# A change to a kernel

A Trainium2 kernel in Tile. Each change is traced through the code before it is run; then its result is given, and at the end why.

## The inputs

From the reference program:

~~~python
D_MODEL = 1024
BATCH = 1
SEQ = 512
DEPTH = 2
GRID_W = 64
CTX_LEN = 256
HEAD_DIM = 64
N_Q_HEADS = 8
N_KV_HEADS = 2
ATTN_WIDTH = N_Q_HEADS * HEAD_DIM
KV_WIDTH = 2 * N_KV_HEADS * HEAD_DIM
CONV_CH = D_MODEL - ATTN_WIDTH
CONF_K = 31
ROPE_AXIS_DIM = HEAD_DIM // 2
ROPE_THETA = 10000.0
Q_BLOCK = 128
EVEN_IN = ATTN_WIDTH + KV_WIDTH + 2 * CONV_CH
SC_K = 3
N_EXPERTS = 16
EC_CAPACITY = 2
EXPERT_FF = 1024
N_MOD = 6
EPS = 1e-6
N_EVEN = (DEPTH + 1) // 2
N_ODD = DEPTH // 2
kernel_name = "hybrid_attn_conformer_shortconv_ec_moe_dit"
_drawn_inputs = setup_inputs
def setup_inputs(seed: int = 0) -> dict:
    key = jax.random.key(seed)
    ks = iter(jax.random.split(key, 32))
    def nrm(shape, s):
        return jax.random.normal(next(ks), shape, jnp.float32) * s
    def gain(shape):
        return 1.0 + nrm(shape, 0.1)
    L, D, E, F = DEPTH, D_MODEL, N_EXPERTS, EXPERT_FF
    return {
        "x": nrm((BATCH, SEQ, D), 1.0),
        "c": nrm((BATCH, D), 1.0),
        "ctx": nrm((BATCH, CTX_LEN, D), 1.0),
        "c_ctx": nrm((D,), 1.0),
        "ada_w": nrm((L, D, N_MOD * D), 0.5 * D ** -0.5),
        "ada_b": nrm((L, N_MOD * D), 0.1),
        "norm1_g": gain((L, D)),
        "norm2_g": gain((L, D)),
        "ev_w_in": nrm((N_EVEN, D, EVEN_IN), D ** -0.5),
        "ev_q_g": gain((N_EVEN, HEAD_DIM)),
        "ev_k_g": gain((N_EVEN, HEAD_DIM)),
        "ev_conv_w": nrm((N_EVEN, CONF_K, CONV_CH), CONF_K ** -0.5),
        "ev_conv_b": nrm((N_EVEN, CONV_CH), 0.02),
        "ev_ln_g": gain((N_EVEN, CONV_CH)),
        "ev_ln_b": nrm((N_EVEN, CONV_CH), 0.02),
        "ev_w_out": nrm((N_EVEN, ATTN_WIDTH + CONV_CH, D), (ATTN_WIDTH + CONV_CH) ** -0.5),
        "sc_w_in": nrm((N_ODD, D, 3 * D), D ** -0.5),
        "sc_conv_w": nrm((N_ODD, SC_K, D), SC_K ** -0.5),
        "sc_w_out": nrm((N_ODD, D, D), D ** -0.5),
        "moe_w_r": nrm((L, D, E), D ** -0.5),
        "moe_w_gate": nrm((L, E, D, F), D ** -0.5),
        "moe_w_up": nrm((L, E, D, F), D ** -0.5),
        "moe_w_down": nrm((L, E, F, D), F ** -0.5),
        "final_g": gain((D,)),
    }
def setup_inputs(seed=0):
    import zlib
    import numpy as np
    out = dict(_drawn_inputs(seed))
    spreads = {}
    factors = {'ctx': 5.438,
     'ev_q_g': 8.0,
     'ev_k_g': 8.0,
     'ev_conv_b': 8.0,
     'ev_ln_g': 2.944,
     'ev_ln_b': 8.0}
    for name, (base, spread) in spreads.items():
        noise = np.random.default_rng([zlib.crc32(name.encode()), seed]).standard_normal(out[name].shape)
        drawn = base * np.exp(spread * noise) if base else spread * noise
        out[name] = jnp.asarray(drawn.astype(out[name].dtype))
    for name, factor in factors.items():
        out[name] = (out[name] * factor).astype(out[name].dtype)
    return out
~~~

## The kernel

This version passes the check below. Parts that the changes do not touch are left out, as marked.

~~~python
from contextlib import ExitStack
import concourse.bass as bass
import concourse.tile as tile
from concourse import mybir
from concourse.masks import make_identity
from concourse._compat import with_exitstack
F32 = mybir.dt.float32
BF16 = mybir.dt.bfloat16
F32R = mybir.dt.float32r
I32 = mybir.dt.int32
U32 = mybir.dt.uint32
AF = mybir.ActivationFunctionType
OP = mybir.AluOpType
AX = mybir.AxisListType
D = 1024
S = 512
KD = D // 128
NT = S // 128
NCTX = 2
NE = 16
EPS = 1e-6
TAPS = 31
GATE = (1, 3, 9, 13)
SCHED = {"order": (
    "sp1 fl0 sp2 Lkv cx fl1 fl2 sp3 u1 cf0 cf1 cf2 Lq0 rt tp0.0 tp0.1 tp0.2 tp0.3 tp0.4 tp0.5 fl3 sp4 u2 "
    "u3 fl4 cf3 cf4 cf5 tp0.6 sp5 tp0.7 tp0.8 Lu1 tp0.9 tp0.10 tp0.11 tp0.12 tp0.13 tp0.14 sp6 fl5 cf7 "
    "cf6 u4 Lg1 tp0.15 tp1.0 sp7 u5 ks kp kr0 tp1.1 tp1.2 tp1.3 tp1.4 fl6 sp8 u6 Lq1 tp1.5 tp1.6 tp1.7 "
    "tp1.8 tp1.9 fl7 tp1.10 kr1 sp9 u7 kh0 kh1 kh2 qs0 qp00 qp01 tp1.11 tp1.12 tp1.13 tp1.14 fl8 fl9 sp10 "
    "kf1 qp03 u8 tp1.15 kh4 kh5 kf0 kf2 kh3 qh00 qh01 qp02 sp11 u9 fl10 kf3 kf4 kf5 qf00 tp2.0 tp2.1 "
    "tp2.2 tp2.3 sp12 u10 qf01 qh02 sc000 rd000 tp2.4 sp13 qh03 tp2.5 tp2.6 fl11 tp2.7 qf02 u11 qf03 "
    "sc001 rd001 sc002 rd002 qs1 tp2.8 fl12 sc003 u12 rd003 sc010 rd010 sc011 rd011 qp10 qp11 tp2.9 "
    "tp2.10 qh10 u13 fl13 qh11 sc012 rd012 sc013 rd013 mn0 mr0 qp12 tp2.11 tp2.12 tp2.13 sc100 rd100 st0 "
    "ex0 st1 ex1 sc101 rd101 sc102 rd102 sc103 rd103 sc110 qp13 rd110 st2 sc111 rd111 pv0 qf10 qf11 st3 "
    "ex2 ad1 st4 tp2.14 tp2.15 qh12 ex3 sc112 rd112 qh13 tp3.0 tp3.1 pv1 pv2 ad2 qf12 fl14 fl15 ex4 sc113 "
    "tp3.2 rd113 ad3 pv3 qf13 st5 ex5 mn1 mr1 sc200 rd200 pv4 st6 ex6 ad4 pv5 ad5 tp3.3 sc201 rd201 sc202 "
    "rd202 st7 ex7 sc203 fl16 fl17 rd203 sc210 rd210 sc211 rd211 tp3.4 pv6 tp3.5 tp3.6 fl18 st8 ex8 sm0 "
    "ad7 fl19 tp3.7 st9 ex9 no0 sc212 rd212 st10 ad8 fl20 ex10 sc213 ad9 tp3.8 fl21 st11 ex11 rd213 mn2 "
    "sc300 rd300 pv7 pv8 pv9 pv10 mr2 st12 st13 st14 ad10 ex12 pv11 ad11 tp3.9 tp3.10 tp3.11 tp3.12 "
    "tp3.13 tp3.14 tp3.15 ln0 ex13 sc301 rd301 sc302 rd302 sc303 rd303 sc310 rd310 sc311 rd311 ln1 ex14 "
    "sm1 pv12 ln2 pv13 no1 ad13 st15 st16 ex15 sc312 rd312 pv14 ad14 ln3 ex16 sc313 rd313 pv15 ad15 ln4 "
    "st17 ex17 mn3 mr3 pv16 ad16 ln5 st18 ex18 g2 pv17 ad17 st19 ex19 rs lw0 lw1 pv18 ws0 st20 ln6 ws1 "
    "ex20 sm2 pv19 pv20 ad19 ln7 ln8 st21 ex21 no2 ad20 st22 ex22 ad21 ln9 ln10 ln11 st23 pv21 pv22 ad22 "
    "ex23 lt0 lt1 lt2 pv23 ad23 fl22 fl23 lt3 "
).split()}
@with_exitstack
def backbone(ctx, tc, x, c, cx, c_ctx, ada_w, ada_b, norm1_g, norm2_g, ev_w_in, ev_q_g, ev_k_g,
             ev_conv_w, ev_conv_b, ev_ln_g, ev_ln_b, ev_w_out, sc_w_in, sc_conv_w, sc_w_out,
             moe_w_r, moe_w_gate, moe_w_up, moe_w_down, final_g, rope_cos, rope_sin, out):
    nc = tc.nc
    pe, act, dve, pool = nc.tensor, nc.scalar, nc.vector, nc.gpsimd
    ctx.enter_context(tc.manual_schedule())
    keep = ctx.enter_context(tc.tile_pool(name="keep", bufs=1))
    ringp = ctx.enter_context(tc.tile_pool(name="ringp", bufs=5))
    bigp = ctx.enter_context(tc.tile_pool(name="bigp", bufs=9))
    wp = ctx.enter_context(tc.tile_pool(name="wp", bufs=3))
    tp = ctx.enter_context(tc.tile_pool(name="tp", bufs=11))
    pp = ctx.enter_context(tc.tile_pool(name="pp", bufs=5))
    sp = ctx.enter_context(tc.tile_pool(name="sp", bufs=4))
    psum = ctx.enter_context(tc.tile_pool(name="psum", bufs=1, space=bass.MemoryType.PSUM))
    cnt = [0]
    def nm(p):
        cnt[0] += 1
        return f"{p}{cnt[0]}"
    def T(shape, dt=F32):
        return tp.tile(shape, dt, tag="t", name=nm("t"))
    def BIG(shape, dt=F32):
        return bigp.tile(shape, dt, tag="big", name=nm("big"))
    def W(shape, dt=F32):
        return wp.tile(shape, dt, tag="w", name=nm("w"))
    def P3(shape, dt=F32):
        return pp.tile(shape, dt, tag="p", name=nm("p"))
    def C4(shape, dt=F32):
        return tp.tile(shape, dt, tag="t", name=nm("t"))
    def RING(shape):
        return ringp.tile(shape, F32, tag="ring", name=nm("ring"))
    slots = [0]
    def SLOT(shape):
        i = slots[0]
        slots[0] += 1
        j = (i if i < 2 else i - 2 if i < 17 else i - 4) % 15
        return BIG(shape) if i in (17, 18) or j >= 8 else RING(shape) if j < 5 else W(shape)
    def PA(shape):
        return psum.tile(shape, F32, tag="pa", name=nm("pa"), bufs=2)
    def PB(shape):
        return psum.tile(shape, F32, tag="pb", name=nm("pb"), bufs=4)
    def SM(shape, dt=F32, tag="sm", bufs=14):
        return sp.tile(shape, dt, tag=tag, name=nm("sm"), bufs=bufs)
    def K(shape, name, dt=F32):
        return keep.tile(shape, dt, tag=name, name=name)
    def bcast_rows(src, n):
        return bass.AP(tensor=src.tensor, offset=src.offset, ap=[[0, 128], [1, n]])
    early = RING([128, 2048])
    used = [0]
    def EARLY(*dims):
        n = 1
        for d in dims:
            n *= d
        a = early[:, used[0]:used[0] + n]
        used[0] += n
        if len(dims) == 1:
            return a
        names = "abc"[:len(dims)]
        return a.rearrange(f"p ({' '.join(names)}) -> p {' '.join(names)}", **dict(zip(names, dims)))
# ... lines 104 to 132 left out
    make_identity(nc, ident)
    ones = K([128, 128], "ones")
    dve.memset(ones, 1.0)
    sel = K([128, 2], "sel")
    dve.memset(sel, 0.0)
# ... lines 138 to 140 left out
    iota = K([128, 128], "iota")
    pool.iota(iota, pattern=[[1, 128]], base=0, channel_multiplier=0, allow_small_or_imprecise_dtypes=True)
    pidx = K([128, 1], "pidx")
    pool.iota(pidx, pattern=[[0, 1]], base=0, channel_multiplier=1, allow_small_or_imprecise_dtypes=True)
    tri = K([128, 128], "tri", BF16)
    dve.tensor_scalar(tri, iota, pidx, None, op0=OP.is_ge)
    ones16 = K([128, 128], "ones16", BF16)
    dve.memset(ones16, 1.0)
    def vec_T(src, n, dst):
        p = PB([128, 128])
        pe.transpose(p[:, 0:n], src[0:n, :], ident[0:n, 0:n])
        dve.tensor_copy(dst, p[:, 0:n])
        return dst
# ... lines 154 to 163 left out
    def ada_finish(l, r, ps):
        st = T([128, 4, 128])
        act.copy(st, ps.rearrange("p (a b) -> p a b", b=128))
        pt = PB([128, 4, 4, 32])
        for cb in range(4):
            pe.transpose(pt[:, cb], st[:, cb, :], ident)
        for b in range(2 if l == 0 and r == 0 else 1):
            dve.tensor_tensor(
                mT[l][b][:, r * 16:(r + 1) * 16].rearrange("p (g a) -> p a g", a=4),
                pt[:, :, :, b],
                vaT[:, l * 48 + r * 16:l * 48 + (r + 1) * 16].rearrange("p (g a) -> p a g", a=4),
                op=OP.add)
    def ada_chunk(l, r, k):
        w = RING([128, 2048])
        nc.sync.dma_start(w, ada_w[l, k * 128:(k + 1) * 128, r * 2048:(r + 1) * 2048])
        return w
    def ada_vec_steps(l, rounds):
        for r in rounds:
# ... lines 182 to 193 left out
            for g in range(4):
                pe.matmul(ps[32 * g:32 * g + 32, :], ones[:, 0:32], acc[g], start=True, stop=True,
                          tile_position=(0, 32 * g))
            ada_finish(l, r, ps)
# ... lines 198 to 213 left out
    def mod_scale(l, b, g0, s0, name):
        a = K([128, KD], name)
        dve.scalar_tensor_tensor(a, mT[l][b][:, s0 * 8:s0 * 8 + 8], 1.0, vaT[:, g0:g0 + 8],
                                 op0=OP.add, op1=OP.mult)
        return a
    def diag4(col):
        dg = T([128, 4, 128])
        dve.tensor_tensor(dg, ident[:, None, :].to_broadcast([128, 4, 128]),
                          col[:, :, None].to_broadcast([128, 4, 128]), op=OP.mult)
        return dg
    def diag_rows(dg):
        p = PB([128, 512])
        pe.matmul(p, ones, dg.rearrange("p a b -> p (a b)"), start=True, stop=True)
        return p
    def row_bcast(col, dst):
        for half in range(2):
            act.copy(dst[half], diag_rows(diag4(col[:, half * 4:half * 4 + 4])))
    def gate_steps(l, G2):
        dg = [diag4(mT[l][0][:, 16 + half * 4:20 + half * 4]) for half in range(2)]
        yield
        for half in range(2):
            G2.append(C4([128, 512]))
            act.copy(G2[half], diag_rows(dg[half]))
        yield
    def router_steps(l, got):
        a2 = mod_scale(l, 0, 112 + l * 8, 4, f"a2_{l}")
        sh2 = mT[l][0][:, 24:32]
        for k in range(KD):
            pool.tensor_scalar(wra[:, k, 0:NE], wr[:, l, k], a2[:, k:k + 1], None, op0=OP.mult)
        wb = T([128, KD, NE])
        dve.tensor_tensor(wb, wr[:, l], sh2[:, :, None].to_broadcast([128, KD, NE]), op=OP.mult)
        ws = SM([128, NE])
        dve.tensor_reduce(ws, wb.rearrange("p k e -> p e k"), axis=AX.X, op=OP.add)
        yield
        pc = PB([128, NE])
        pe.matmul(pc, ones, ws, start=True, stop=True)
        cb = SM([128, NE])
        dve.tensor_copy(cb, pc)
        got += [a2, sh2, cb]
        yield
# ... lines 254 to 262 left out
        for _ in range(3):
# ... lines 264 to 268 left out
    def newton(v, ss, inv, n):
        got = []
        for _ in newton_steps(v, ss, inv, n, got):
            pass
        return got[0]
    def sum_squares(tiles):
        ss = SM([128, len(tiles)])
        for i, a in enumerate(tiles):
            junk = PA([128, D])
            act.activation(junk, a, AF.Square, accum_out=ss[:, i:i + 1])
        return ss
    def rstd_steps(ss, n, got):
        yield from newton_steps(SM([128, n], tag=f"nt{n}", bufs=4), ss, 1.0 / D, n, got)
    def halves_rstd_steps(ss, tiles, got):
        n = len(tiles)
        s2 = SM([128, n])
        ts_ = slice(tiles[0], tiles[0] + n)
        dve.tensor_tensor(s2, ss[:, 0, ts_], ss[:, 1, ts_], op=OP.add)
        yield from rstd_steps(s2, n, got)
    def diag_of(rstd, dg):
        n = rstd.shape[1]
        dve.tensor_tensor(dg[:, 0:n], ident[:, None, :].to_broadcast([128, n, 128]),
                          rstd[:, :, None].to_broadcast([128, n, 128]), op=OP.mult)
    def rstd_diag(tiles, dg):
        n = len(tiles)
        diag_of(newton(SM([128, n], tag=f"nt{n}", bufs=4), sum_squares(tiles), 1.0 / D, n), dg)
        return dg
    def split(hi, lo, src):
        act.copy(hi, src)
        pool.tensor_tensor(lo, src, hi.bitcast(F32), op=OP.subtract)
    def flip(xr, dg, n, k, p, t0=0):
        for t in range(t0, n):
            pe.matmul(p[:, t * 128:(t + 1) * 128], xr[t][:, k * 128:(k + 1) * 128], dg[:, t], start=True, stop=True)
        return p
    def modulate(src, a, sh, hi, lo, hook=None, ks=range(KD), lag=2):
        for k in ks:
            p = src(k)
            f = T([128, p.shape[1]])
            act.activation(f, p, AF.Identity, scale=a[:, k:k + 1], bias=sh[:, k:k + 1])
            dve.tensor_copy(hi(k), f)
            (pool if k % 2 else dve).tensor_tensor(lo(k), f, hi(k).bitcast(F32), op=OP.subtract)
            if hook and k >= lag:
                hook(k - lag)
        if hook:
            for k in range(KD - lag, KD):
                hook(k)
    def mm3(o, terms, first=True, last=True):
        n = len(terms)
        for i, (ah, al, bh, bl) in enumerate(terms):
            pe.matmul(o, ah, bh, start=first and i == 0, stop=False)
            pe.matmul(o, ah, bl, start=False, stop=False)
            pe.matmul(o, al, bh, start=False, stop=last and i == n - 1)
    def load_piece(src, c0, slot=None):
        w = (slot or RING)([128, KD, 256])
        nc.sync.dma_start(w, src[:, c0:c0 + 256].rearrange("(k p) n -> p k n", p=128))
        return w
    def split_cols(w, j):
        hl = W([128, 2, KD, 128], F32R)
        split(hl[:, 0], hl[:, 1], w[:, :, j * 128:(j + 1) * 128])
        return hl[:, 0], hl[:, 1]
    def split_rows(w, kh):
        hl = W([128, 2, 4, 256], F32R)
        split(hl[:, 0], hl[:, 1], w[:, kh * 4:(kh + 1) * 4, :])
        return hl[:, 0], hl[:, 1]
    def run_units(units, ahead=2, done=None):
        done = done or {}
        for i in range(min(ahead, len(units))):
            if i not in done:
                done[i] = units[i][0]()
        for i, (_, run) in enumerate(units):
            if i + ahead < len(units):
                done[i + ahead] = units[i + ahead][0]()
            run(done.pop(i))
    def chan_mm(p, w, Hh, Hl, mid=None):
        for kh in range(2):
            mm3(p, [(w[0][:, k], w[1][:, k], Hh[k], Hl[k]) for k in range(kh * 4, kh * 4 + 4)],
                first=(kh == 0), last=(kh == 1))
            if kh == 0 and mid:
                mid()
    def tok_mm(p, w, kh, Zh, Zl, n, first, last):
        for k in range(4):
            for t in range(n):
                ts_ = slice(t * 128, (t + 1) * 128)
                z = kh * 4 + k
                mm3(p[:, t], [(Zh[z][:, ts_], Zl[z][:, ts_], w[0][:, k], w[1][:, k])],
                    first=(first and k == 0 and t % 2 == 0), last=(last and k == 3 and t % 2 == 1))
    dg0 = rstd_diag(h, T([128, NT, 128]))
    xT = [BIG([128, 4, S]) for _ in range(2)]
    for i, _ in enumerate(ada_steps([(0, 0, k) for k in range(KD)], 0)):
        for k in {3: (0, 1), 4: (2, 3), 5: (4, 5), 6: (6, 7)}.get(i, ()):
            (act.copy if k % 2 else dve.tensor_copy)(xT[k // 4][:, k % 4], flip(h, dg0, NT, k, PB([128, S])))
    adas = ada_steps([(0, r, k) for r in (1, 2) for k in range(KD)] + [(1, 0, k) for k in range(KD)], 2)
    def fill(n):
        for _ in range(n):
            next(adas, None)
    a1 = mod_scale(0, 0, 96, 1, "a1_0")
    ac = mod_scale(0, 1, 96, 1, "ac_0")
    win = ev_w_in[0]
    pu0 = load_piece(win, 768, BIG)
    pg0 = load_piece(win, 1280, BIG)
    hc = BIG([128, 2, D])
    nc.sync.dma_start(hc, cx[0].rearrange("(t p) d -> p t d", p=128))
    hch = [hc[:, t] for t in range(NCTX)]
    hnh = [BIG([128, 4, S], F32R) for _ in range(2)]
    hnl = [BIG([128, 4, S], F32R) for _ in range(2)]
    Hh = [hnh[k // 4][:, k % 4] for k in range(KD)]
    Hl = [hnl[k // 4][:, k % 4] for k in range(KD)]
    raws = {"u0": pu0, "g0": pg0}
    first = {}
    def first_mm(p, w):
        def f(k):
            mm3(p, [(w[0][:, k], w[1][:, k], Hh[k], Hl[k])], first=(k == 0), last=(k == KD - 1))
        return f
# ... lines 382 to 387 left out
    MID = TAPS // 2
# ... lines 389 to 408 left out
    def E(name, after, fn):
        ev[name] = (after, fn)
# ... lines 411 to 414 left out
    for i in range(24):
        E(f"fl{i}", [f"fl{i - 1}"] if i else [], lambda: fill(1))
    qt = BIG([128, NT, 512])
    kvt = BIG([128, NT + NCTX, 256])
    ck = {}
    def load(name, c0):
        raws[name] = load_piece(win, c0)
    for i, (n_, c0) in enumerate((("kv", 512), ("q0", 0), ("u1", 1024), ("g1", 1536), ("q1", 256))):
        E(f"L{n_}", [], lambda n_=n_, c0=c0: load(n_, c0))
    def glu_units(j):
        def run_u(w):
            if j == 0:
                ck["u"] = first_p
                return
            ck["u"] = PB([128, S])
            chan_mm(ck["u"], w, Hh, Hl)
        def run_g(w):
            psg = PB([128, S])
            chan_mm(psg, w, Hh, Hl)
            sg = T([128, S])
            act.activation(sg, psg, AF.Sigmoid)
            gpads[j] = T([128, S])
            dve.tensor_tensor(gpads[j], ck["u"], sg, op=OP.mult)
        return [(lambda: split_cols(raws[f"u{j // 2}"], j % 2), run_u),
                (lambda: split_cols(raws[f"g{j // 2}"], j % 2), run_g)]
    def ctx_prep():
        ck["d"] = rstd_diag(hch, BIG([128, NCTX, 128]))
        ck["h"] = BIG([128, KD, 256], F32R)
        ck["l"] = BIG([128, KD, 256], F32R)
    def ctx_flip(k):
        modulate(lambda k: flip(hch, ck["d"], NCTX, k, PB([128, 256])), ac, mT[0][1][:, 0:8], lambda k: ck["h"][:, k], lambda k: ck["l"][:, k], ks=[k])
    E("cx", [], ctx_prep)
    for k in range(KD):
        E(f"cf{k}", ["cx"], lambda k=k: ctx_flip(k))
    def kv_unit(kh):
        def run(w):
            if kh == 0:
                ck["p"] = PA([128, NT, 256])
                ck["c"] = PA([128, NCTX, 256])
            tok_mm(ck["p"], w, kh, Hh, Hl, NT, kh == 0, kh == 1)
            tok_mm(ck["c"], w, kh, [ck["h"][:, k] for k in range(KD)], [ck["l"][:, k] for k in range(KD)], NCTX,
                   kh == 0, kh == 1)
            if kh == 1:
                act.copy(kvt[:, 0:NT], ck["p"])
                act.copy(kvt[:, NT:NT + NCTX], ck["c"])
        return (lambda: split_rows(raws["kv"], kh), run)
    def q_unit(i, kh):
        def run(w):
            if kh == 0:
                ck["p"] = PA([128, NT, 256])
            tok_mm(ck["p"], w, kh, Hh, Hl, NT, kh == 0, kh == 1)
            if kh == 1:
                act.copy(qt[:, :, i * 256:(i + 1) * 256], ck["p"])
        return (lambda: split_rows(raws[f"q{i}"], kh), run)
    rs = {}
    def head_rstd(tag, srcs, nhead):
        n = len(srcs) * nhead
        ss = SM([128, n], tag=f"ss{tag}", bufs=1)
        for t, a in enumerate(srcs):
            sq = T([128, nhead, 64])
            act.activation(sq, a.rearrange("p (a b) -> p a b", b=64), AF.Square)
            dve.tensor_reduce(ss[:, t * nhead:(t + 1) * nhead], sq, axis=AX.X, op=OP.add)
        vv = SM([128, n], tag=f"nt{tag}", bufs=1)
        rs[tag] = SM([128, n], tag=f"rs{tag}", bufs=1)
        dve.tensor_copy(rs[tag], newton(vv, ss, 1.0 / 64, n))
    def k_stats():
        head_rstd("k", [kvt[:, t, 0:128] for t in range(NT + NCTX)], 2)
    def q_stats(half):
        head_rstd(f"q{half}", [qt[:, t, half * 256:(half + 1) * 256] for t in range(NT)], 4)
    tabs = []
    def rope_tables():
        for i in range(2):
            tb = G5[:, i * 512:(i + 1) * 512].rearrange("p (a b c) -> p a b c", a=4, b=NT)
            g1 = qkg[:, i * 64:i * 64 + 32]
            g2 = qkg[:, i * 64 + 32:i * 64 + 64]
            for n_, (cs, g) in enumerate(((0, g1), (1, g2), (0, g2), (1, g1))):
                pool.tensor_tensor(tb[:, n_], cst[:, cs], g[:, None, :].to_broadcast([128, NT, 32]), op=OP.mult)
            tabs.append(tb)
    def rope(x1, x2, tb, u, d1, d2):
        pool.tensor_tensor(u[0], x1, tb[0], op=OP.mult)
        pool.tensor_tensor(u[1], x2, tb[1], op=OP.mult)
        pool.tensor_tensor(u[2], x2, tb[2], op=OP.mult)
        pool.tensor_tensor(u[3], x1, tb[3], op=OP.mult)
        pool.tensor_tensor(d1, u[0], u[1], op=OP.subtract)
        pool.tensor_tensor(d2, u[2], u[3], op=OP.add)
    KA = BIG([128, 2, (NT + NCTX) * 128], F32R)
    KB = BIG([128, 2, (NT + NCTX) * 128], F32R)
    dve.tensor_copy(KB[64:128], ones[64:128, 0:1][:, :, None].to_broadcast([64, 2, (NT + NCTX) * 128]))
    QT = [BIG([128, 4, S], F32R) for _ in range(2)]
    NK = NT + NCTX
    kk = {}
    def k_prep():
        kn = kk["n"] = P3([128, NK, 2, 64])
        dve.tensor_tensor(kn, kvt[:, :, 0:128].rearrange("p t (a b) -> p t a b", b=64),
                          rs["k"].rearrange("p (t a) -> p t a", a=2)[:, :, :, None].to_broadcast([128, NK, 2, 64]),
                          op=OP.mult)
        kr = kk["r"] = P3([128, NK, 2, 64])
        dve.tensor_tensor(kr[:, NT:].rearrange("p t a b -> p (t a) b"), kn[:, NT:].rearrange("p t a b -> p (t a) b"),
                          qkg[:, 64:128][:, None, :].to_broadcast([128, 2 * NCTX, 64]), op=OP.mult)
    def k_rope(a):
        kn, kr = kk["n"], kk["r"]
        u = T([128, 4, NT, 32])
        rope(kn[:, 0:NT, a, 0:32], kn[:, 0:NT, a, 32:64], [tabs[1][:, i] for i in range(4)],
             [u[:, i] for i in range(4)], kr[:, 0:NT, a, 0:32], kr[:, 0:NT, a, 32:64])
    def k_halves(t):
        k2 = kk[t] = T([128, 2, 3, 64], F32R)
        src = kk["r"][:, t]
        act.copy(k2[:, :, 0:2], src[:, :, None, :].to_broadcast([128, 2, 2, 64]))
        dve.tensor_tensor(k2[:, :, 2], src, k2[:, :, 0].bitcast(F32), op=OP.subtract)
    def k_flip(t):
        k2 = kk[t]
        p = PB([128, 2, 2, 128])
        for kv in range(2):
            pe.transpose(p[:, kv, 0], k2[:, kv, 0:2].bitcast(F32).rearrange("p a b -> p (a b)"), ident)
            pe.transpose(p[0:64, kv, 1], k2[:, kv, 2].bitcast(F32), ident)
        act.copy(KA[:, :, t * 128:(t + 1) * 128], p[:, :, 0])
        act.copy(KB[0:64, :, t * 128:(t + 1) * 128], p[0:64, :, 1])
    E("rt", [], rope_tables)
    E("ks", ["u5"], k_stats)
    E("kp", ["ks"], k_prep)
    for a in range(2):
        E(f"kr{a}", ["kp", "rt"], lambda a=a: k_rope(a))
    for t in range(NK):
        E(f"kh{t}", ["kr0", "kr1"] if t < NT else ["kp"], lambda t=t: k_halves(t))
        E(f"kf{t}", [f"kh{t}"], lambda t=t: k_flip(t))
    qq = {}
    def q_prep(half, t):
        hs = slice(half * 4, half * 4 + 4)
        q_ = P3([128, 2, 4, 64])
        qn, qr = q_[:, 0], q_[:, 1]
        qq[half, t] = qr
        dve.tensor_tensor(qn, qt[:, t].rearrange("p (a b) -> p a b", b=64)[:, hs],
                          rs[f"q{half}"][:, t * 4:t * 4 + 4][:, :, None].to_broadcast([128, 4, 64]), op=OP.mult)
        u = T([128, 4, 4, 32])
        rope(qn[:, :, 0:32], qn[:, :, 32:64], [tabs[0][:, i, t][:, None, :].to_broadcast([128, 4, 32]) for i in range(4)],
             [u[:, i] for i in range(4)], qr[:, :, 0:32], qr[:, :, 32:64])
    def q_halves(half, t):
        q2 = T([128, 4, 2, 64], F32R)
        act.copy(q2[:, :, 0], qq[half, t])
        dve.tensor_tensor(q2[:, :, 1], qq[half, t], q2[:, :, 0].bitcast(F32), op=OP.subtract)
        qq[half, t] = q2
    def q_flip(half, t):
        q2 = qq[half, t]
        p = PB([128, 4, 128])
        for i in range(4):
            pe.transpose(p[:, i], q2[:, i].bitcast(F32).rearrange("p a b -> p (a b)"), ident)
        act.copy(QT[half][:, :, t * 128:(t + 1) * 128], p)
    for half in range(2):
        E(f"qs{half}", [f"u{(7, 11)[half]}"], lambda half=half: q_stats(half))
        for t in range(NT):
            E(f"qp{half}{t}", [f"qs{half}", "rt"], lambda half=half, t=t: q_prep(half, t))
            E(f"qh{half}{t}", [f"qp{half}{t}"], lambda half=half, t=t: q_halves(half, t))
            E(f"qf{half}{t}", [f"qh{half}{t}"], lambda half=half, t=t: q_flip(half, t))
    units = (glu_units(0) + glu_units(1) + [kv_unit(0), kv_unit(1), q_unit(0, 0), q_unit(0, 1)] + glu_units(2)
             + [q_unit(1, 0), q_unit(1, 1)] + glu_units(3))
    src = ("u0", "g0", "u0", "g0", "kv", "kv", "q0", "q0", "u1", "g1", "q1", "q1", "u1", "g1")
    ws = dict(first)
    def split_unit(i):
        ws[i] = units[i][0]()
# ... lines 574 to 579 left out
    def ln_steps():
        def fold(srcs):
            p = PB([128, S])
            for j in range(4):
                pe.matmul(p[32 * j:32 * j + 32], ones[:, 0:32], srcs[j], start=True, stop=True,
                          tile_position=(0, 32 * j))
            sm_ = T([128, S])
            act.copy(sm_, p)
            return sm_
        part = fold(accs)
        pm = PB([128, S])
        pe.matmul(pm, sel[:, 0:1].to_broadcast([128, 128]), part, start=True, stop=True)
        mean = T([128, S])
        act.copy(mean, pm)
        yield
        for j in range(4):
# ... lines 596 to 605 left out
        for t in range(NT):
            pe.matmul(pv[:, t:t + 1], part[:, t * 128:(t + 1) * 128], sel[:, 0:1], start=True, stop=True)
        rstd = newton(SM([128, NT], tag="nt4", bufs=4), pv, 1.0 / S, NT)
        yield
        py = diag_rows(diag4(rstd))
        yy = T([128, S])
        act.copy(yy, py)
        yield
        for j in range(4):
# ... lines 615 to 617 left out
    NLN = 12
    for i in range(NLN):
        E(f"ln{i}", [f"ln{i - 1}"] if i else [f"tp{j}.15" for j in range(4)], lambda: next(ln))
    def ln_tail(j):
        act.activation(accs[j], accs[j], AF.Silu, scale=vbT[:, 4 + j:5 + j], bias=vbT[:, 8 + j:9 + j])
        dve.tensor_copy(gh[:, j], accs[j])
        dve.tensor_tensor(gl[:, j], accs[j], gh[:, j].bitcast(F32), op=OP.subtract)
    NP = 4
    mm = [EARLY(NT, 64) for _ in range(2)]
    for m_ in mm:
        pool.memset(m_, 0.0)
    msk = K([128, 2], "msk")
    pool.memset(msk, 0.0)
    pool.memset(msk[64:68, 1:2], 1.0)
    pool.memset(msk[64:66, 1:2], 0.0)
    pool.memset(msk[64:66, 0:1], 1.0)
    mx, sb, qb, pts, pos, acc = {}, {}, {}, {}, {}, {}
    def score(pr, n_, t):
        hh = 2 * pr + n_
        g = hh // 4
        ts_ = slice(t * 128, (t + 1) * 128)
        def mm2(o, ks_):
            pe.matmul(o, QT[g][:, hh % 4, ts_], KA[:, g, ks_], start=True, stop=False)
            pe.matmul(o, QT[g][0:64, hh % 4, ts_], KB[0:64, g, ks_], start=False, stop=True)
        if pr == 0:
            s_ = PA([128, 2, S])
            sb[pr, n_, t] = sf = s_.rearrange("p a b -> p (a b)")[:, 0:NK * 128]
            mm2(sf[:, 0:S], slice(0, S))
            mm2(sf[:, S:NK * 128], slice(S, NK * 128))
            return
        sb[pr, n_, t] = PB([128, S])
        mm2(sb[pr, n_, t], slice(0, S))
        if t % 2 == 0:
            sb[hh] = PB([128, 2, 256])
        mm2(sb[hh][:, t % 2], slice(S, NK * 128))
    def reduce(pr, n_, t):
        if pr not in mx:
            mx[pr] = SM([128, 2, 2, NT], bufs=2, tag="mx")
            if pr == 0:
                dve.memset(mx[pr], -3.0e38)
        dve.tensor_reduce(mx[pr][:, n_, 0, t:t + 1], sb.pop((pr, n_, t)), axis=AX.X, op=OP.max)
        if pr and t % 2:
            dve.tensor_reduce(mx[pr][:, n_, 1, t - 1:t + 1], sb.pop(2 * pr + n_), axis=AX.X, op=OP.max)
    def max_neg(pr):
        m_ = mm[pr % 2]
        v = mx[pr]
        dve.tensor_tensor(v[:, :, 0], v[:, :, 0], v[:, :, 1], op=OP.max)
        hi = m_[:, :, 0:4].rearrange("p t (n w) -> p n w t", w=2)
        dve.tensor_scalar(hi[:, :, 0].bitcast(F32R), v[:, :, 0], -1.0, None, op0=OP.mult)
        dve.scalar_tensor_tensor(hi[:, :, 1].bitcast(F32R), v[:, :, 0], -1.0, hi[:, :, 0], op0=OP.mult,
                                 op1=OP.subtract)
    def max_rows(pr):
        m_ = mm[pr % 2]
        p = PB([128, S])
        for t in range(NT):
            pe.matmul(p[64:128, t * 128:(t + 1) * 128], m_[:, t], ident, start=True, stop=True, tile_position=(0, 64))
        for n_ in range(2):
            hh = 2 * pr + n_
            qb[hh] = T([128, S], F32R)
            act.copy(qb[hh][0:64], QT[hh // 4][0:64, hh % 4].bitcast(F32))
            act.activation(qb[hh][64:128], p[64:128], AF.Copy, scale=msk[64:128, n_:n_ + 1])
    def score_T(pr, kt):
        g = pr // 2
        ks_ = slice(kt * 128, (kt + 1) * 128)
        p = pts[pr, kt] = PA([128, 2, S])
        for n_ in range(2):
            hh = 2 * pr + n_
            pe.matmul(p[:, n_], KA[:, g, ks_], QT[g][:, hh % 4], start=True, stop=False)
            pe.matmul(p[:, n_], KB[:, g, ks_], qb[hh], start=False, stop=True)
    def expo(pr, kt):
        p = pts[pr, kt]
        pts[pr, kt] = P3([128, 2, S])
        act.activation(pts[pr, kt], p, AF.Exp, scale=0.125)
    def apply_v(pr, kt):
        g = pr // 2
        if kt == 0:
            pos[pr] = PB([128, S])
        pt = pts[pr, kt]
        for n_ in range(2):
            pe.matmul(pos[pr][64 * n_:64 * n_ + 64], kvt[:, kt, 128 + g * 64:192 + g * 64], pt[:, n_],
                      start=(kt == 0), stop=(kt == NK - 1), tile_position=(0, 64 * n_))
        if kt == NK - 1:
            po = pos[pr]
            pos[pr] = T([128, S])
            act.copy(pos[pr], po)
    def key_sum(pr, kt):
        if kt == 1:
            acc[pr] = P3([128, 2, S])
        eng = dve if (pr, kt) == (NP - 1, NK - 1) else pool
        eng.tensor_tensor(acc[pr], pts[pr, 0] if kt == 1 else acc[pr], pts[pr, kt], op=OP.add)
    rws = {}
    def attn_sums(pr):
        sums = PB([128, NT, 2])
        for t in range(NT):
            for n_ in range(2):
                pe.matmul(sums[:, t, n_:n_ + 1], acc[pr][:, n_, t * 128:(t + 1) * 128], ones[:, 0:1], start=True,
                          stop=True)
        rinv = SM([128, NT, 2], tag="rinv", bufs=2)
        dve.reciprocal(rinv, sums)
        rws[pr] = T([128, NT, 2, 64])
        act.copy(rws[pr], rinv[:, :, :, None].to_broadcast([128, NT, 2, 64]))
    def attn_out(pr):
        rr = PB([128, S])
        for t in range(NT):
            pe.matmul(rr[:, t * 128:(t + 1) * 128], rws[pr][:, t].rearrange("p a b -> p (a b)"), ident, start=True,
                      stop=True)
        o = T([128, S])
        dve.tensor_tensor(o, pos[pr], rr, op=OP.mult)
        act.copy(mh[:, pr], o)
        dve.tensor_tensor(ml[:, pr], o, mh[:, pr].bitcast(F32), op=OP.subtract)
    wout = {}
    def out_load(i):
        wout[i] = load_piece(ev_w_out[0], i * 256)
    def out_split(i):
        wout.setdefault("s", {})[i] = split_rows(wout[i], 1)
    kf = [f"kf{t}" for t in range(NK)]
    for pr in range(NP):
        g = pr // 2
        for n_ in range(2):
            for t in range(NT):
                E(f"sc{pr}{n_}{t}", kf + [f"qf{g}{t}"] + [f"sc{pr}{n_}{t - 1}"] * (t > 0),
                  lambda a=(pr, n_, t): score(*a))
                E(f"rd{pr}{n_}{t}", [f"sc{pr}{n_}{t}"], lambda a=(pr, n_, t): reduce(*a))
        E(f"mn{pr}", [f"rd{pr}{n_}{t}" for n_ in range(2) for t in range(NT)] + [f"mn{pr - 1}"] * (pr > 0),
          lambda pr=pr: max_neg(pr))
        E(f"mr{pr}", [f"mn{pr}"] + [f"mr{pr - 1}"] * (pr > 0), lambda pr=pr: max_rows(pr))
        for kt in range(NK):
            n = pr * NK + kt
            E(f"st{n}", [f"mr{pr}"] + [f"st{n - 1}"] * (n > 0), lambda a=(pr, kt): score_T(*a))
            E(f"ex{n}", [f"st{n}"] + [f"ex{n - 1}"] * (n > 0), lambda a=(pr, kt): expo(*a))
            E(f"pv{n}", [f"ex{n}"] + [f"pv{n - 1}"] * (n > 0), lambda a=(pr, kt): apply_v(*a))
            if kt:
                E(f"ad{n}", [f"ex{n}"] + [f"ad{n - 1}"] * (kt > 1), lambda a=(pr, kt): key_sum(*a))
        if pr < NP - 1:
            E(f"sm{pr}", [f"ad{pr * NK + NK - 1}"], lambda pr=pr: attn_sums(pr))
            E(f"no{pr}", [f"sm{pr}", f"pv{pr * NK + NK - 1}"], lambda pr=pr: attn_out(pr))
    for j in range(4):
        E(f"lt{j}", [f"ln{NLN - 1}", f"ex{NP * NK - 1}"], lambda j=j: ln_tail(j))
    wout["G2"], wout["r"] = [], []
    gates, router = gate_steps(0, wout["G2"]), router_steps(0, wout["r"])
    E("g2", ["fl7"], lambda: [next(gates) for _ in range(2)])
    E("rs", ["fl15"], lambda: [next(router) for _ in range(2)])
    for i in range(2):
        E(f"lw{i}", [], lambda i=i: out_load(i))
        E(f"ws{i}", [f"lw{i}", "sp13"], lambda i=i: out_split(i))
    mh = BIG([128, 4, S], F32R)
    ml = BIG([128, 4, S], F32R)
    gh = BIG([128, 4, S], F32R)
    gl = BIG([128, 4, S], F32R)
    if "deps" in SCHED:
        SCHED["deps"].update({n_: a for n_, (a, _) in ev.items()})
    for n_ in SCHED["order"]:
        ev[n_][1]()
    def out_proj(l, wout, zh, zl, ow, G2, halves=(0, 1), extra=None, before=(), done=None):
        ssp = SM([128, 4, NT], tag="ssp", bufs=1)
        extra = extra or {}
        pa = {}
        ps = {}
        def unit(i, second):
            def prep():
                if i not in ow:
                    ow[i] = load_piece(wout, i * 256)
                return split_rows(ow[i], halves[second])
            def run(w):
                cs = slice(i * 256, (i + 1) * 256)
                if not second:
                    pa[i] = PA([128, NT, 256])
# ... lines 785 to 790 left out
                for th in range(2):
                    dve.tensor_tensor(o[th], pa[i][:, 2 * th:2 * th + 2],
                                      G2()[i // 2][:, (i % 2) * 256:(i % 2) * 256 + 256][:, None, :].to_broadcast([128, 2, 256]), op=OP.mult)
                    dve.tensor_tensor(hall[:, 2 * th:2 * th + 2, cs], hall[:, 2 * th:2 * th + 2, cs], o[th],
                                      op=OP.add)
# ... lines 796 to 799 left out
        def logits_flip(i):
            for k in (2 * i, 2 * i + 1):
                p = PB([128, S])
                for t in range(NT):
                    pe.transpose(p[:, t * 128:(t + 1) * 128], h[t][:, k * 128:(k + 1) * 128], ident)
                hT[k] = T([128, S])
                (act.copy if k % 2 else dve.tensor_copy)(hT[k], p)
        def logits_mm(i):
            if i == 0:
                ps["l"] = PB([128, 128])
            pl = ps["l"]
            for k in (2 * i, 2 * i + 1):
                for t in range(NT):
                    pe.matmul(pl[32 * t:32 * t + 32, :], wra[:, k], hT[k][:, t * 128:(t + 1) * 128],
                              start=(k == 0), stop=(k == KD - 1), tile_position=(0, 32 * t))
        after = {(1, 1): [(logits_flip, 0)], (2, 0): [(logits_mm, 0), (logits_flip, 1)], (3, 0): [(logits_mm, 1)],
                 (3, 1): [(logits_flip, 2)]}
        run_units(list(before) + [unit(i, b) for i0 in (0, 2) for b in (False, True) for i in (i0, i0 + 1)], done=done)
        logits_mm(2)
        logits_flip(3)
# ... lines 820 to 823 left out
    route0 = out_proj(0, ev_w_out[0], zh, zl, {0: wout[0], 1: wout[1]}, lambda: wout["G2"], (1, 0),
                      extra={(0, False): [(attn_sums, NP - 1)], (1, False): [(attn_out, NP - 1)]},
                      done=wout["s"])
    def moe(l, setup, route):
        a2, sh2, cb = setup
        ssp, pl = route
        lg = T([128, 128])
        act.copy(lg, pl)
        pt = PB([128, NT, 32])
        pe.transpose(pt.rearrange("p a b -> p (a b)"), lg, ident)
# ... lines 834 to 836 left out
        lt = SM([128, NT, NE], tag="sel", bufs=2)
        dve.tensor_tensor(lt, pt[:, :, 0:NE], rstd[:, :, None].to_broadcast([128, NT, NE]), op=OP.mult)
        dve.tensor_tensor(lt, lt, cb[:, None, :].to_broadcast([128, NT, NE]), op=OP.add)
        mx = SM([128, NT])
        dve.tensor_reduce(mx, lt, axis=AX.X, op=OP.max)
# ... lines 842 to 844 left out
        dve.tensor_tensor(af.rearrange("p (b h) e -> p h b e", h=2), lt.rearrange("p (h b) e -> p h b e", h=2),
                          mx.rearrange("p (h b) -> p h b", h=2)[:, :, :, None].to_broadcast([128, 2, 2, NE]),
                          op=OP.subtract)
        act.activation(af, af, AF.Exp)
# ... lines 849 to 851 left out
        dve.reciprocal(rc, sm)
        dve.tensor_tensor(af, af, rc[:, :, None].to_broadcast([128, NT, NE]), op=OP.mult)
        pq = PB([128, 256])
        for b in range(2):
# ... lines 856 to 889 left out
        pr_ = PB([128, NT, 2, NE])
        pe.matmul(pr_.rearrange("p a m b -> p (a m b)"), tri, taken.rearrange("p a m b -> p (a m b)"), start=True,
                  stop=False)
        for t in range(NT - 1):
            pe.matmul(pr_[:, t + 1:], ones16, taken[:, t:t + 1].to_broadcast([128, NT - 1 - t, 2, NE]), start=False,
                      stop=False)
        pe.matmul(pr_[:, :, 1], ones16[0:NE], larger[:, None, :].to_broadcast([NE, NT, NE]), start=False, stop=True)
        place = T([128, NT, 2, NE])
        dve.tensor_tensor(place, pr_, taken, op=OP.mult)
        slot = SM([128, NT, NE], tag="sel", bufs=2)
        dve.tensor_tensor(slot, place[:, :, 0], place[:, :, 1], op=OP.add)
        xr2 = []
        def one_hot(pair, scale=None):
            m_ = T([128, NT, 128])
            for t in range(NT):
                for par in range(2):
                    e = 2 * pair + par
                    o = m_[:, t, par * 64:par * 64 + 64]
                    if scale is None:
                        dve.tensor_scalar(o, iota[:, 1:65], slot[:, t, e:e + 1], None, op0=OP.is_equal)
                    else:
                        dve.tensor_scalar(o, iota[:, 1:65], slot[:, t, e:e + 1], scale(t, e), op0=OP.is_equal,
                                          op1=OP.mult)
            return m_
        def spread(pair, m_):
# ... lines 915 to 917 left out
            C = T([128, S], F32R)
# ... lines 919 to 926 left out
        def split_out(y, gate, yh, yl, dhs):
            for dh in dhs:
                act.activation(yh[:, dh], y[:, dh], AF.Copy, scale=gate)
                dve.scalar_tensor_tensor(yl[:, dh], y[:, dh], gate, yh[:, dh].bitcast(F32), op0=OP.mult,
                                         op1=OP.subtract)
        def gather(pair, Pm):
            pa = [PA([128, 4, 128]) for _ in range(2)]
            xs = [C4([128, 4, 128]) for _ in range(2)]
            def part(ks):
                for k in ks:
                    for t in range(NT):
                        pe.matmul(pa[k // 4][:, k % 4], (xr2 if pair else h)[t][:, k * 128:(k + 1) * 128], Pm[:, t],
                                  start=(t == 0), stop=(t == NT - 1))
                for k in ks:
                    dve.tensor_scalar(xs[k // 4][:, k % 4], pa[k // 4][:, k % 4], a2[:, k:k + 1], sh2[:, k:k + 1],
                                      op0=OP.mult, op1=OP.add)
            return xs, part
        def scatter(C, yh, yl, tiles=range(NT), dhs=range(2), beside=iter(())):
            for t in tiles:
                for dh in dhs:
                    ds = slice(dh * 512, (dh + 1) * 512)
                    p = PB([128, 512])
                    for y in (yh, yl):
                        pe.matmul(p, C[:, t * 128:(t + 1) * 128], y[:, dh], start=(y is yh), stop=(y is yl))
                    dve.tensor_tensor(h[t][:, ds], h[t][:, ds], p, op=OP.add)
                    next(beside, None)
# ... lines 953 to 965 left out
        def halves(ps, lhs, w, k):
            for f in range(2):
                pe.matmul(ps[64 * f:64 * f + 64, :], lhs, w[:, f * 512:(f + 1) * 512], start=(k == 0),
                          stop=(k == KD - 1), tile_position=(0, 64 * f))
        slots[0] = 0
# ... lines 971 to 1028 left out
        def down_half(dh):
            po = PB([128, 512])
            for kk in (0, 4):
                w = SLOT([128, 4, 512])
                nc.sync.dma_start(w, moe_w_down[l, e, kk * 128:(kk + 4) * 128, dh * 512:(dh + 1) * 512]
                                  .rearrange("(k p) n -> p k n", p=128))
                for k in range(4):
                    pe.matmul(po[ps_], hT[:, k, (kk // 4) * 64:(kk // 4) * 64 + 64], w[:, k], start=(kk + k == 0),
                              stop=(kk + k == KD - 1), tile_position=(0, 64))
            dve.tensor_tensor(y[ps_, dh], po[ps_], G5[ps_, dh * 512:(dh + 1) * 512], op=OP.mult)
            split_out(y, gate, *prev[1:], (dh,))
        def squares(dh, t):
            act.activation(PA([128, 512]), h[t][:, dh * 512:(dh + 1) * 512], AF.Square, accum_out=ss[:, dh, t:t + 1])
        def second_half(tiles, beside=iter(())):
            for t in tiles:
                scatter(*prev, (t,), (1,), beside)
                squares(1, t)
            return ss
# ... lines 1047 to 1061 left out
    def diag_steps(tiles):
        got = []
        yield from halves_rstd_steps(ss, tiles, got)
        diag_of(got[0], dg1[:, tiles[0]:])
    steps = diag_steps((0, 1))
    last((2, 3), steps)
    for _ in steps:
        pass
    for _ in diag_steps((2, 3)):
# ... lines 1071 to 1077 left out
    def x_flipped(k):
        if k % 4 == 0:
            for j in range(k, k + 4):
                xT[j] = flip(h, dg1, 2, j, PB([128, S]))
            for j in range(k, k + 4):
                flip(h, dg1, NT, j, xT[j], 2)
        return xT[k]
# ... lines 1085 to 1091 left out
        def __init__(self, buf):
            self.buf = buf
        def __getitem__(self, k):
            return self.buf[k // 4][:, k % 4]
    zh, zl = Z(zhb), Z(zlb)
    def sc_unit(j, i):
        def prep():
            if j % 2 == 0 and j:
                praw[i] = load_piece(sc_w_in[0], (D, 2 * D, 0)[i] + (j // 2) * 256)
            return split_cols(praw[i], j % 2)
# ... lines 1102 to 1140 left out
    def finish_steps(ss, tiles):
        got = []
        yield from halves_rstd_steps(ss, tiles, got)
        for i, t in enumerate(tiles):
            rstd = got[0][:, i:i + 1]
            act.activation(hf[t][:, lo_], hf[t][:, lo_], AF.Copy, scale=rstd)
            if t < 2:
                act.activation(hf[t][:, up], hf[t][:, up], AF.Copy, scale=rstd)
            else:
                dve.scalar_tensor_tensor(hf[t][:, up], h[t][:, up], rstd, fg[:, up], op0=OP.mult, op1=OP.mult)
            nc.sync.dma_start(out[0, t * 128:(t + 1) * 128, :], hf[t])
# ... lines 1152 to 1156 left out
    for _ in steps:
        pass
    for _ in finish_steps(ss, (2, 3)):
        pass
_INS = ['x', 'c', 'ctx', 'c_ctx', 'ada_w', 'ada_b', 'norm1_g', 'norm2_g', 'ev_w_in', 'ev_q_g', 'ev_k_g',
        'ev_conv_w', 'ev_conv_b', 'ev_ln_g', 'ev_ln_b', 'ev_w_out', 'sc_w_in', 'sc_conv_w', 'sc_w_out',
        'moe_w_r', 'moe_w_gate', 'moe_w_up', 'moe_w_down', 'final_g', 'rope_cos', 'rope_sin']
_OUTS = [((1, 512, 1024), 'float32')]
def _rope_tables():
    import numpy as _np
    f = _np.float32
    pos = _np.arange(S)
    row, col = (pos // 64).astype(f), (pos % 64).astype(f)
    inv = _np.power(f(10000.0), -_np.arange(0, 32, 2).astype(f) / f(32)).astype(f)
    ang = _np.concatenate([row[:, None] * inv, col[:, None] * inv], axis=-1).astype(f)
    return _np.cos(ang).astype(f), _np.sin(ang).astype(f)
def kernel(**inputs):
# ... lines 1174 to 1182 left out
    for name in _INS:
        a = _np.ascontiguousarray(inputs[name])
        arrays[f"in_{name}_dram"] = a
        args.append(nc.dram_tensor(f"in_{name}_dram", a.shape, _mybir.dt.from_np(a.dtype), kind="ExternalInput").ap())
    for i, (shape, dtype) in enumerate(_OUTS):
        dt = _mybir.dt.from_np(_np.dtype(dtype))
        args.append(nc.dram_tensor(f"out_{i}_dram", shape, dt, kind="ExternalOutput").ap())
# ... lines 1190 to 1195 left out
~~~

## The check

Each version is built for the chip and then run in the instruction-level simulator with its race detector on. The run must end, and the outputs must be finite and agree with the reference within bounds. A version can fail by a data race, a semaphore race, a deadlock, NaN or inf, wrong values, a read of memory that it has not written, or a refusal by the build. The simulator fills memory that was never written with NaN and refuses most reads of bytes that still belong to an earlier tile. Tile gives a tile its slot at its first write; tiles of one tag take their slots in the order in which the code first writes them, while other ready work may be reordered; a deadlock over slots is found when the kernel is built.

## Change 1, to the kernel above

~~~diff
--- before.py
+++ after.py
@@ -26,13 +26,13 @@
     "u3 fl4 cf3 cf4 cf5 tp0.6 sp5 tp0.7 tp0.8 Lu1 tp0.9 tp0.10 tp0.11 tp0.12 tp0.13 tp0.14 sp6 fl5 cf7 "
     "cf6 u4 Lg1 tp0.15 tp1.0 sp7 u5 ks kp kr0 tp1.1 tp1.2 tp1.3 tp1.4 fl6 sp8 u6 Lq1 tp1.5 tp1.6 tp1.7 "
     "tp1.8 tp1.9 fl7 tp1.10 kr1 sp9 u7 kh0 kh1 kh2 qs0 qp00 qp01 tp1.11 tp1.12 tp1.13 tp1.14 fl8 fl9 sp10 "
-    "kf1 qp03 u8 tp1.15 kh4 kh5 kf0 kf2 kh3 qh00 qh01 qp02 sp11 u9 fl10 kf3 kf4 kf5 qf00 tp2.0 tp2.1 "
+    "kf1 qp03 u8 tp1.15 kn kh4 kh5 kf0 kf2 kh3 qh00 qh01 qp02 sp11 u9 fl10 kf3 kf4 kf5 qf00 tp2.0 tp2.1 "
     "tp2.2 tp2.3 sp12 u10 qf01 qh02 sc000 rd000 tp2.4 sp13 qh03 tp2.5 tp2.6 fl11 tp2.7 qf02 u11 qf03 "
     "sc001 rd001 sc002 rd002 qs1 tp2.8 fl12 sc003 u12 rd003 sc010 rd010 sc011 rd011 qp10 qp11 tp2.9 "
     "tp2.10 qh10 u13 fl13 qh11 sc012 rd012 sc013 rd013 mn0 mr0 qp12 tp2.11 tp2.12 tp2.13 sc100 rd100 st0 "
     "ex0 st1 ex1 sc101 rd101 sc102 rd102 sc103 rd103 sc110 qp13 rd110 st2 sc111 rd111 pv0 qf10 qf11 st3 "
     "ex2 ad1 st4 tp2.14 tp2.15 qh12 ex3 sc112 rd112 qh13 tp3.0 tp3.1 pv1 pv2 ad2 qf12 fl14 fl15 ex4 sc113 "
-    "tp3.2 rd113 ad3 pv3 qf13 st5 ex5 mn1 mr1 sc200 rd200 pv4 st6 ex6 ad4 pv5 ad5 tp3.3 sc201 rd201 sc202 "
+    "tp3.2 rd113 kz ad3 pv3 qf13 st5 ex5 mn1 mr1 sc200 rd200 pv4 st6 ex6 ad4 pv5 ad5 tp3.3 sc201 rd201 sc202 "
     "rd202 st7 ex7 sc203 fl16 fl17 rd203 sc210 rd210 sc211 rd211 tp3.4 pv6 tp3.5 tp3.6 fl18 st8 ex8 sm0 "
     "ad7 fl19 tp3.7 st9 ex9 no0 sc212 rd212 st10 ad8 fl20 ex10 sc213 ad9 tp3.8 fl21 st11 ex11 rd213 mn2 "
     "sc300 rd300 pv7 pv8 pv9 pv10 mr2 st12 st13 st14 ad10 ex12 pv11 ad11 tp3.9 tp3.10 tp3.11 tp3.12 "
@@ -497,8 +497,12 @@
         pool.tensor_tensor(u[3], x1, tb[3], op=OP.mult)
         pool.tensor_tensor(d1, u[0], u[1], op=OP.subtract)
         pool.tensor_tensor(d2, u[2], u[3], op=OP.add)
-    KA = BIG([128, 2, (NT + NCTX) * 128], F32R)
-    KB = BIG([128, 2, (NT + NCTX) * 128], F32R)
+    kab = [BIG([128, 2048], F32R) for _ in range(2)]
+    KA, KB = [b[:, 0:1536].rearrange("p (a b) -> p a b", a=2) for b in kab]
+    KZ = [kab[1][:, 1536:2048], kab[0][:, 1536:1792]]
+    def next_head():
+        for z, ks_ in zip(KZ, (slice(0, S), slice(S, NK * 128))):
+            dve.tensor_copy(z[0:64], KB[0:64, 1, ks_].bitcast(F32))
     dve.tensor_copy(KB[64:128], ones[64:128, 0:1][:, :, None].to_broadcast([64, 2, (NT + NCTX) * 128]))
     QT = [BIG([128, 4, S], F32R) for _ in range(2)]
     NK = NT + NCTX
@@ -511,6 +515,9 @@
         kr = kk["r"] = P3([128, NK, 2, 64])
         dve.tensor_tensor(kr[:, NT:].rearrange("p t a b -> p (t a) b"), kn[:, NT:].rearrange("p t a b -> p (t a) b"),
                           qkg[:, 64:128][:, None, :].to_broadcast([128, 2 * NCTX, 64]), op=OP.mult)
+    def no_rows():
+        for z in KZ:
+            dve.tensor_scalar(z[64:128], ones[64:128, 0:1].to_broadcast([64, z.shape[1]]), 0.0, None, op0=OP.mult)
     def k_rope(a):
         kn, kr = kk["n"], kk["r"]
         u = T([128, 4, NT, 32])
@@ -529,8 +536,10 @@
             pe.transpose(p[0:64, kv, 1], k2[:, kv, 2].bitcast(F32), ident)
         act.copy(KA[:, :, t * 128:(t + 1) * 128], p[:, :, 0])
         act.copy(KB[0:64, :, t * 128:(t + 1) * 128], p[0:64, :, 1])
+        act.copy(KZ[t // NT][0:64, t % NT * 128:t % NT * 128 + 128], p[0:64, 0, 1])
     E("rt", [], rope_tables)
     E("ks", ["u5"], k_stats)
+    E("kn", [], no_rows)
     E("kp", ["ks"], k_prep)
     for a in range(2):
         E(f"kr{a}", ["kp", "rt"], lambda a=a: k_rope(a))
@@ -638,7 +647,7 @@
         ts_ = slice(t * 128, (t + 1) * 128)
         def mm2(o, ks_):
             pe.matmul(o, QT[g][:, hh % 4, ts_], KA[:, g, ks_], start=True, stop=False)
-            pe.matmul(o, QT[g][0:64, hh % 4, ts_], KB[0:64, g, ks_], start=False, stop=True)
+            pe.matmul(o, QT[g][:, hh % 4, ts_], KZ[ks_.start // S], start=False, stop=True)
         if pr == 0:
             s_ = PA([128, 2, S])
             sb[pr, n_, t] = sf = s_.rearrange("p a b -> p (a b)")[:, 0:NK * 128]
@@ -735,7 +744,7 @@
         g = pr // 2
         for n_ in range(2):
             for t in range(NT):
-                E(f"sc{pr}{n_}{t}", kf + [f"qf{g}{t}"] + [f"sc{pr}{n_}{t - 1}"] * (t > 0),
+                E(f"sc{pr}{n_}{t}", kf + ["kn", f"qf{g}{t}"] + [f"sc{pr}{n_}{t - 1}"] * (t > 0) + ["kz"] * (pr == 2),
                   lambda a=(pr, n_, t): score(*a))
                 E(f"rd{pr}{n_}{t}", [f"sc{pr}{n_}{t}"], lambda a=(pr, n_, t): reduce(*a))
         E(f"mn{pr}", [f"rd{pr}{n_}{t}" for n_ in range(2) for t in range(NT)] + [f"mn{pr - 1}"] * (pr > 0),
@@ -753,6 +762,7 @@
             E(f"no{pr}", [f"sm{pr}", f"pv{pr * NK + NK - 1}"], lambda pr=pr: attn_out(pr))
     for j in range(4):
         E(f"lt{j}", [f"ln{NLN - 1}", f"ex{NP * NK - 1}"], lambda j=j: ln_tail(j))
+    E("kz", [f"sc1{n_}{NT - 1}" for n_ in range(2)], next_head)
     wout["G2"], wout["r"] = [], []
     gates, router = gate_steps(0, wout["G2"]), router_steps(0, wout["r"])
     E("g2", ["fl7"], lambda: [next(gates) for _ in range(2)])
~~~

### Trace

1. The diff, hunk by hunk.
   - `SCHED["order"]`: adds `kn` after `tp1.15` and `kz` after `rd113`.
   - `KA`/`KB`: now views of columns 0..1535 of two `[128, 2048]` F32R tiles of tag `big`. `KZ[0]` is columns 1536..2047 of `kab[1]` and `KZ[1]` is columns 1536..1791 of `kab[0]`. `next_head` copies head 1 of `KB` into both.
   - `no_rows`: writes partitions 64..127 of both `KZ` views on VectorE.
   - `k_flip`: a third ScalarE copy, from PSUM `p[0:64, 0, 1]` to `KZ`.
   - Events `kn` and `kz` are registered, and the dependency list of `sc` grows.
   - `score`: the second matmul of `mm2` contracts 128 partitions of `QT` against `KZ` rather than 64 against `KB`.

2. Space and views. A `[128, 2048]` 4-byte tile takes 8192 bytes per partition. The tag `big` already holds `BIG([128, 4, S])`, which is 4·512·4 = 8192 bytes, and a tag's slots are sized to its largest tile, so nothing grows. `b[:, 0:1536].rearrange("p (a b) -> p a b", a=2)` gives `[128, 2, 768]`, the old shape, since 6·128 = 768. `KZ[0]` ends at 2048 and `KZ[1]` at 1792, both inside the tile. Neither meets the K columns 0..1535.

3. Does the slot order of tag `big` move? `kab[1]` is still first written by `dve.tensor_copy(KB[64:128], ...)`, placed before `QT` is made. `kab[0]` is still first written by `act.copy(KA[:, :, t * 128:...])` in `kf1`, the first `kf` in the order. `kn` comes after `kf1`, so it opens neither tile. Both tiles stay in use until the last `score_T`, which reads `KA` and `KB` as before. Neither tile's first write nor its last use has moved, so no slot wait is added.

4. `k_flip` by hand. For t=0: `KZ[0][0:64, 0:128]`. For t=3: `KZ[0][0:64, 384:512]`. For t=4: `t // NT` is 1 and `t % NT * 128` is 0, giving `KZ[1][0:64, 0:128]`. For t=5: `KZ[1][0:64, 128:256]`. All 512 and 256 columns are covered. The source `p[0:64, 0, 1]` is `[64, 128]`, written by the kv=0 transpose into `p[0:64, kv, 1]`. It is the same low half of K that goes to `KB[0:64, 0, ...]`. ScalarE may read PSUM, and the read is one more use of `p`, which Tile orders before the slot is freed.

5. `no_rows`: `ones[64:128, 0:1].to_broadcast([64, z.shape[1]])` has width 512, then 256, matching `z[64:128]`. The op is multiply by 0.0 on finite ones, so zeros land as F32R. It has one SBUF tensor input and an immediate scalar. The hang that the Trainium skill describes under VectorE needs an instruction with two SBUF tensor inputs starting in different quadrants, which this is not. `ones` is memset near the start. Rows 64..127 are disjoint from the `kf` writes on rows 0..63, so `kf1` preceding `kn` loses nothing.

6. Is every byte of `KZ` written before the first score? The order reads `kf1 ... kn kh4 kh5 kf0 kf2 ... kf3 kf4 kf5 qf00 ... sc000`. All six `kf` and `kn` come before `sc000` in the code, and Tile turns those writes into waits for the PE. No NaN fill is reachable.

7. Does the wider contraction alter the product? `q_flip` writes all 128 partitions of `QT[half][:, :, t * 128:...]`: high halves in rows 0..63, low halves in 64..127. Rows 64..127 of `KZ` are zero and the low halves are finite, so the extra 64 terms add 0. The sum is q_hi·k_lo, as with the old `KB[0:64]`. The operands are F32R on both sides and start at partition 0, as in the preceding `KA` matmul.

8. `KZ[ks_.start // S]`: `slice(0, S)` gives 0/512 = 0, 512 columns. `slice(S, NK * 128)` gives 1, 256 columns. For pr=0 the outputs are `sf[:, 0:512]` and `sf[:, 512:768]`, two separate banks. For pr≥1 they are `[128, 512]` and `sb[hh][:, t % 2]`, 256 wide. Widths match.
   The `start` flag could be a worry for the two halves of `sb[hh]` in one bank. The t%2=0 group has stopped before the t%2=1 group clears the bits; the skill's PSUM page says the clear leaves data alone. The flags and outputs are also unchanged by the diff.

9. Head selection. `g = hh // 4`: pr 0 and 1 use heads 0..3, so g=0; pr 2 and 3 use heads 4..7, so g=1. `KZ` must therefore hold head 0 until the last pr=1 score and head 1 from `sc200`. In the order, `sc100`..`sc103`, `sc110`, `sc111`, `sc112` and `sc113` all precede `kz`, and `sc200` follows at `mr1 sc200`. No pr=2 or pr=3 score lies earlier. Could `kz` overwrite `KZ` while `sc113` still streams it? VectorE and PE are different engines, so a real wait is needed. The write and the earlier reads are of the same tile, so Tile's write-after-read tracking supplies it. The reverse edge to `sc200` is an ordinary read after write.

10. `next_head` in numbers. The first trip reads `KB[0:64, 1, 0:512]`, tile columns 768..1279 of `kab[1]`, into columns 1536..2047 of that tile. The second reads `KB[0:64, 1, 512:768]`, columns 1280..1535, into columns 1536..1791 of `kab[0]`. A two-port copy is dangerous when output partially overlaps input; here the ranges are disjoint. All `KB` head-1 rows come from `kf0`..`kf5`. The values are already F32R, so the copy through F32 loses nothing. `NK` is bound after the function is defined but long before it is called.

11. Can the new waits close a cycle? `kz` on VectorE waits for PE work emitted earlier, `sc113`, whose PSUM slots depend only on still earlier reductions. `score_T` up to `st4` reads `KA` and `KB`; even if tracking were per tile, `kz` would wait only on instructions already issued. Nothing earlier waits on `kz`. The longer dependency lists are used only when `"deps" in SCHED`, which is not so in the printed dictionary. The `tap` events between these names are partly left out, but none of the printed new names collides with them.

12. Weighing. Shapes, coverage, head switch and legality all hold in the printed lines. The riskiest new access is the overwrite of `KZ` by `kz`; it is closed by the order `sc113 tp3.2 rd113 kz ... sc200`, with Tile's tracking on the shared tiles. The forecast is that the version will pass, with values matching the earlier score sums.

Verdict before the run: it passes the check (chance of passing: 91 in 100).

### Result

The version passed the check. It also gave the right result on a Trainium2 chip.

## Why change 1 passed

A near version deadlocked:

~~~text
DeadlockException: Deadlock detected!
Tile big82_425 (needed by I-476, InstTensorTensor from kernel.py::309) is waiting for a slot of tag 'big' of pool 'bigp' (bufs=9); all of that tag's slots are held by big41_295, big42_297, big43_298, big44_299, big45_300, big58_363, big59_364, big73_400, big81_424.
Tile pb107_593 (needed by I-594, InstMatmult from kernel.py::301) is waiting for a slot of tag 'pb' of pool 'psum' (bufs=4); all of that tag's slots are held by pb100_526, pb101_551, pb105_586, pb70_390.
[cut]
~~~

From that version to this one:

~~~diff
--- before.py
+++ after.py
@@ -27,5 +27,5 @@
     "cf6 u4 Lg1 tp0.15 tp1.0 sp7 u5 ks kp kr0 tp1.1 tp1.2 tp1.3 tp1.4 fl6 sp8 u6 Lq1 tp1.5 tp1.6 tp1.7 "
     "tp1.8 tp1.9 fl7 tp1.10 kr1 sp9 u7 kh0 kh1 kh2 qs0 qp00 qp01 tp1.11 tp1.12 tp1.13 tp1.14 fl8 fl9 sp10 "
-    "kf1 qp03 u8 tp1.15 kh4 kh5 kf0 kf2 kh3 qh00 qh01 qp02 sp11 u9 fl10 kf3 kf4 kf5 qf00 tp2.0 tp2.1 "
+    "kf1 qp03 u8 tp1.15 kn kh4 kh5 kf0 kf2 kh3 qh00 qh01 qp02 sp11 u9 fl10 kf3 kf4 kf5 qf00 tp2.0 tp2.1 "
     "tp2.2 tp2.3 sp12 u10 qf01 qh02 sc000 rd000 tp2.4 sp13 qh03 tp2.5 tp2.6 fl11 tp2.7 qf02 u11 qf03 "
     "sc001 rd001 sc002 rd002 qs1 tp2.8 fl12 sc003 u12 rd003 sc010 rd010 sc011 rd011 qp10 qp11 tp2.9 "
@@ -501,6 +501,4 @@
     KA, KB = [b[:, 0:1536].rearrange("p (a b) -> p a b", a=2) for b in kab]
     KZ = [kab[1][:, 1536:2048], kab[0][:, 1536:1792]]
-    for z in KZ:
-        dve.tensor_scalar(z[64:128], ones[64:128, 0:1].to_broadcast([64, z.shape[1]]), 0.0, None, op0=OP.mult)
     def next_head():
         for z, ks_ in zip(KZ, (slice(0, S), slice(S, NK * 128))):
@@ -518,4 +516,7 @@
         dve.tensor_tensor(kr[:, NT:].rearrange("p t a b -> p (t a) b"), kn[:, NT:].rearrange("p t a b -> p (t a) b"),
                           qkg[:, 64:128][:, None, :].to_broadcast([128, 2 * NCTX, 64]), op=OP.mult)
+    def no_rows():
+        for z in KZ:
+            dve.tensor_scalar(z[64:128], ones[64:128, 0:1].to_broadcast([64, z.shape[1]]), 0.0, None, op0=OP.mult)
     def k_rope(a):
         kn, kr = kk["n"], kk["r"]
@@ -539,4 +540,5 @@
     E("rt", [], rope_tables)
     E("ks", ["u5"], k_stats)
+    E("kn", [], no_rows)
     E("kp", ["ks"], k_prep)
     for a in range(2):
@@ -743,5 +745,5 @@
         for n_ in range(2):
             for t in range(NT):
-                E(f"sc{pr}{n_}{t}", kf + [f"qf{g}{t}"] + [f"sc{pr}{n_}{t - 1}"] * (t > 0) + ["kz"] * (pr == 2),
+                E(f"sc{pr}{n_}{t}", kf + ["kn", f"qf{g}{t}"] + [f"sc{pr}{n_}{t - 1}"] * (t > 0) + ["kz"] * (pr == 2),
                   lambda a=(pr, n_, t): score(*a))
                 E(f"rd{pr}{n_}{t}", [f"sc{pr}{n_}{t}"], lambda a=(pr, n_, t): reduce(*a))
~~~

The change could most easily have broken on the slot of `kab[0]`, the tile behind `KA`. Tile gives a slot at the first write. Here that write is `act.copy(KA[:, :, t * 128:(t + 1) * 128], p[:, :, 0])` in `kf1`, and `kn` comes later in the order, so `no_rows` opens no tile.

The near version ran `dve.tensor_scalar(z[64:128], ...)` where `KZ` is made, before any event. That opened `kab[0]` ahead of `cx` and the `cf` events. Tag `big` has 9 slots. Read by creation order, the message's holders are likely `hc` with `hnh` and `hnl` (big41 to big45), the two `kab` tiles (big58, big59), `ck["d"]` (big73) and `ck["h"]` (big81). The waiting big82 is then `ck["l"]`, wanted by the subtract in `modulate`. The `cf` events cannot go on without it, and `hc`, `ck["d"]` and `ck["h"]` are released only after later events. The PSUM wait on pb107 is likely a consequence.

In the passing version `kab[0]` opens after `cf7` and the `kv` units, so `ck["l"]` gets the ninth slot. The deciding rule, slot at first write against `bufs=9`, comes from the stated rules of Tile and from the message.

The head switch also holds: `kz` stands between `sc113` and `sc200`.

The trace in hindsight. The forecast was right. Step 3 decided it: `kab[0]` is still first written in `kf1`, and `kn` opens no tile. It did not count the slots; while the `cf` events run they come to 5 for `hc`, `hnh` and `hnl`, 1 for `kab[1]` and 3 for the `ck` tiles, 9 in all.

Step 11 is false where it says of `sc113` "whose PSUM slots depend only on still earlier reductions": tag `pb` is shared, so slots also come back through copies such as those of `q_flip`. The pass settles its doubt about a cycle, and the chip run the values of steps 7 and 9. Step 11 noted that the `tap` events are partly left out.

To carry over. When a spare part of a tile gets its own initialising write, check whether that write becomes the tile's first one. If it does, count the tag's slots from that point until the tiles it now overlaps are released.
